# A change to a kernel

A Trainium2 kernel in raw Bass. Each change is traced through the code before it is run; then its result is given, and at the end why.

## The inputs

From the reference program:

~~~python
D_MODEL = 1024
BATCH = 1
SEQ = 256
DEPTH = 2
DEC_BATCH = 1
DEC_SEQ = 32
PAST_LEN = 512
CHUNK = 64
PLE_DIM = 256
MLA_HEADS = 8
NOPE_DIM = 64
ROPE_DIM = 32
V_DIM = 64
Q_LORA = 384
KV_LORA = 256
ROPE_THETA = 10000.0
Q_BLOCK = 128
ATTN_SCALE = (NOPE_DIM + ROPE_DIM) ** -0.5
HG_HEADS = 4
HG_DK = 128
HG_DV = 128
HG_FDIM = HG_HEADS * HG_DK
HG_IDIM = HG_HEADS * HG_DV
HG_BLOCK = 16
N_GROUPS = 4
EXPERTS_PER_GROUP = 8
N_EXPERTS = N_GROUPS * EXPERTS_PER_GROUP
TOP_K = 2
D_EXPERT = 512
MOE_BLOCK = 128
DN_ALPHA = (2 * DEPTH) ** 0.25
DN_BETA = (8 * DEPTH) ** -0.25
EPS = 1e-6
SPLITS = (Q_LORA, KV_LORA, ROPE_DIM, HG_FDIM, HG_FDIM, HG_IDIM, HG_IDIM, D_MODEL, D_MODEL)
D_IN = Q_LORA + KV_LORA + ROPE_DIM + 2 * HG_FDIM + 2 * HG_IDIM + 2 * D_MODEL
kernel_name = 'hybrid_mla_hgrn2_hmoe_stream_step'
~~~

The reference program's inputs, by name, type and shape:

~~~text
x_prompt: float32 [1, 256, 1024]
x_sample: float32 [1, 32, 1024]
p_prompt: float32 [2, 1, 256, 256]
p_sample: float32 [2, 1, 32, 256]
cache_ckv: float32 [2, 1, 512, 256]
cache_krope: float32 [2, 1, 512, 32]
state_hgrn: float32 [2, 1, 4, 128, 128]
ln0_g: float32 [1024]
ln0_b: float32 [1024]
w_in: float32 [2, 1024, 4768]
q_norm: float32 [2, 384]
w_uq: float32 [2, 384, 768]
kv_norm: float32 [2, 256]
w_uk: float32 [2, 256, 8, 64]
w_uv: float32 [2, 256, 8, 64]
hg_lb: float32 [2, 512]
hg_norm: float32 [2, 512]
w_br_a: float32 [2, 512, 1024]
w_br_b: float32 [2, 512, 1024]
w_out: float32 [2, 1024, 1024]
ln1_g: float32 [2, 1024]
ln1_b: float32 [2, 1024]
w_router_group: float32 [2, 1024, 4]
w_router_expert: float32 [2, 1024, 32]
w_e_gate: float32 [2, 32, 1024, 512]
w_e_up: float32 [2, 32, 1024, 512]
w_e_down: float32 [2, 32, 512, 1024]
w_ple: float32 [2, 256, 1024]
w_ple_gate: float32 [2, 1024, 1024]
ln2_g: float32 [2, 1024]
ln2_b: float32 [2, 1024]
~~~

## The kernel

This version passes the check below. Parts that the changes do not touch are left out, as marked.

~~~python
import numpy as np
import concourse.bass as bass
from concourse import mybir
from contextlib import ExitStack
F32 = mybir.dt.float32
I32 = mybir.dt.int32
U32 = mybir.dt.uint32
ALU = mybir.AluOpType
ACT = mybir.ActivationFunctionType
AX = mybir.AxisListType
D = 1024
SEQ, DEC, PAST = 256, 32, 512
DEPTH = 2
# ... lines 14 to 16 left out
QL, KVL = 384, 256
# ... lines 18 to 25 left out
P = 128
NT = [128, 128, 32]
T0 = [0, 128, 256]
# ... lines 29 to 33 left out
RING, SLOT = 8, 2048
ARENA_SLOTS = 10
MASK_SLOT, LB_SLOT, XT_SLOT, LNW_SLOT, ACC_SLOT = range(RING + ARENA_SLOTS, RING + ARENA_SLOTS + 5)
SLOTS = RING + ARENA_SLOTS + 5
QUAD, QUADS, CAP = 4, EXPERTS // 4, 32
MAX_PASS = -(-T // CAP)
RANK0 = 512
C_ID, C_IOTA, C_ROPE, C_TRI, C_ONE, C_MASK = np.cumsum([0, 128, 32, 192, 128, 128]).tolist()
# ... lines 42 to 82 left out
def part_places(t, j):
    at, out = 0, []
# ... lines 85 to 102 left out
MOE_PIECES = [(w, h, e) for w in ("eg", "eu", "ed") for h in range(2) for e in range(QUAD)]
# ... lines 104 to 122 left out
def gated_tensor_jobs():
    out = []
    main, side = 0, 0
    def enter(*jobs):
        nonlocal main
        for job in jobs:
            out.append((job, main % 6))
            main += 1
    def gates(place):
        nonlocal side
        for job in place if type(place) is list else GATE_AT.get(place, []):
            out.append((job, 6 + side % 2))
            side += 1
    for t in range(3):
        for j in range(len(PARTS[t])):
            gates(("A", t, j))
            enter(("A", t, j))
            if turns_before(t, j):
                enter(("oT", t - 1))
        gates(("ks", t))
        enter(("ks", t))
        gates(("o", t))
        enter(("o", t), ("Sn", t))
    enter(*[("bra", f) for f in range(4)])
    gates([("bra", f) for f in range(4, EARLY_BRANCHES)])
    enter(("oT", 2))
    later = [("bra", f) for f in range(EARLY_BRANCHES, FEATURES)] + [("brb", f) for f in range(FEATURES)]
    return out + list(zip(later, (5, 0, 1, 2, 3, 7, 6, 5, 0, 4)))
MIX_JOBS = [(("wo", 0, 2), 0), (("wo", 1, 2), 1), (("wo", 0, 0), 2), (("wo", 1, 0), 3), (("t1", 2, 0), 4), (("t1", 2, 1), 5),
            (("rt", 2), 7), (("t1", 0, 0), 0), (("t1", 0, 1), 1), (("wo", 0, 1), 6), (("rt", 0), 3),
            (("rk", 2), 4), (("rk", 0), 5), (("wo", 1, 1), 2), (("t1", 1, 0), 0), (("t1", 1, 1), 1), (("rt", 1), 3),
            (("pl", 0, 2), 2), (("pg", 0, 2), 5), (("rk", 1), 4), (("XT0", 0), 6), (("XT0", 1), 7), (("cnt",), 3)]
MIX_ORDER = [2, 0, 1]
LEVEL_AT = [sum(LEVELS[0:t]) for t in range(4)]
SUMS_AT = [LEVEL_AT[t] + t for t in range(4)]
BANKS = 8
JOBS = tensor_jobs()
GATED_JOBS = gated_tensor_jobs()
ROWS_QUAD = 4
COMBINE_JOBS = [("C", t, j) for t in range(2) for j in range(2)] + [("C", 2)]
LATE_PLAIN = {1: (1, 0), 2: (1, 1), 3: (0, 0)}
def expert_jobs(g):
# ... lines 165 to 167 left out
    combine = [(job, b) for job, b in zip(COMBINE_JOBS, (7, 0, 1, 2, 3))]
    j = [(("G",), 0)] + ([(("ST0",), 4)] if g == 0 else [])
    if g in LATE_PLAIN:
        j += plain(*LATE_PLAIN[g], 2, 3)
    j += [(("U",), 1)] + (plain(0, 1, 2, 3) if g == 0 else [])
    if g:
# ... lines 174 to 180 stand in the diff
        j += tokens
    return j + [(("ST",), 4)] + rows
class Book:
    def __init__(self):
        self.at = {}
        n, uses = 0, [0] * BANKS
        def enter(key, b):
            nonlocal n
            self.at[key] = (n, b, uses[b])
            n += 1
            uses[b] += 1
        for layer in range(DEPTH):
            for k, job in enumerate(JOBS):
                enter((layer,) + job, k % BANKS)
            for job, b in GATED_JOBS + MIX_JOBS:
                enter((layer,) + job, b)
# ... lines 197 to 202 stand in the diff
        return self.at[key][1]
    def uses(self, key):
        return self.at[key][2]
class Steps:
    def __init__(self, eng, sem):
        self.eng, self.sem, self.n = eng, sem, 0
    def step(self, ins):
        self.n += 1
        ins.then_inc(self.sem, 1)
        self.eng.wait_ge(self.sem, self.n)
# ... lines 213 to 234 left out
    free = [dense[k % RING] for k in range(len(PIECES) - RING, len(PIECES))]
# ... lines 236 to 260 left out
    layer, k = divmod(n, LAYER_PIECES)
# ... lines 262 to 264 left out
def place_pieces():
    slots, signals, fills, before = [], [], [], []
    count, last = [0] * SLOTS, [None] * SLOTS
    dense = list(range(RING))
    for layer in range(DEPTH):
# ... lines 270 to 286 left out
SLOT_OF, SIGNAL_OF, FILLS, BEFORE = place_pieces()
def spare_slots(layer):
    first = layer * LAYER_PIECES + len(PIECES)
    last = {SLOT_OF[first + k]: divmod(k, len(MOE_PIECES)) for k in range(QUADS * len(MOE_PIECES))}
# ... lines 291 to 298 left out
def build(nc, x_prompt, x_sample, p_prompt, p_sample, cache_ckv, cache_krope, state_hgrn,
# ... lines 300 to 305 left out
    with ctx:
        def sb(name, cols, dt=F32):
            return ctx.enter_context(nc.sbuf_tensor(name, [P, cols], dt))
        def sem(name):
            return ctx.enter_context(nc.semaphore(name))
# ... lines 311 to 321 left out
        lnw = sb("lnw", 2 * D)[:, :].rearrange("p (k d) -> p k d", k=2)
# ... lines 323 to 326 left out
        sm = sb("small", 192)
        FIRST_SLOT = 6624
        ARENA = FIRST_SLOT + ARENA_SLOTS * SLOT
        arena = sb("arena", ARENA)
        def carve(start, *shape):
            n = int(np.prod(shape))
            assert start + n <= ARENA
            a = arena[:, start:start + n]
            if len(shape) == 2:
                return a.rearrange("p (a b) -> p a b", a=shape[0])
            if len(shape) == 3:
                return a.rearrange("p (a b c) -> p a b c", a=shape[0], b=shape[1])
            return a
# ... lines 340 to 346 left out
        Y = 4320
# ... lines 348 to 395 left out
        acc = carve(0, 2, D)
        acc_w = carve(0, SLOT)
        acc2 = carve(2 * D, 2 * P)
# ... lines 399 to 409 left out
        hid = carve(5568, 512)
        eh = carve(6080, 512)
        hidT = carve(6080, 4, 128)
# ... lines 413 to 418 stand in the diff
        ln_rows = sb("ln_rows", P)
        more_xeT = lbr[:, 0:1024].rearrange("p (c t) -> p c t", c=8)
        more_hidT = lbr[:, 0:512].rearrange("p (c t) -> p c t", c=4)
# ... lines 422 to 424 left out
        ident = cst[:, C_ID:C_ID + P]
# ... lines 426 to 429 left out
        places = sm[:, 128:160]
        eps_col = sm[:, 0:1]
        ssq = sm[:, 1:4]
        ln_st = sm[:, 4:16]
        ln_mv = sm[:, 16:18]
        ln_rs = sm[:, 18:21]
# ... lines 436 to 441 stand in the diff
        oss = sm[:, 96:108]
        mvs = sm[:, 108:114]
        bend = sm[:, 116:128]
        banks = [ctx.enter_context(nc.psum_tensor(f"bank{b}", [P, 512], F32)) for b in range(BANKS)]
# ... lines 446 to 450 left out
        bank_emptied = [sem(f"bank_emptied{b}") for b in range(BANKS)]
# ... lines 452 to 457 left out
        ln_rows_out = sem("ln_rows_out")
# ... lines 459 to 464 left out
        stored = sem("stored")
# ... lines 466 to 469 left out
        ln_var = sem("ln_var")
        ln_rstd = sem("ln_rstd")
        ln_out = sem("ln_out")
# ... lines 473 to 506 left out
        more_chosen = sem("more_chosen")
        more_weights = sem("more_weights")
        more_matmuls = sem("more_matmuls")
# ... lines 510 to 515 stand in the diff
        def job_read(eng, key):
            eng.wait_ge(bank_emptied[book.bank(key)], book.uses(key) + 1)
        def emptied(ins, key):
            return ins.then_inc(bank_emptied[book.bank(key)], 1)
        def bank(key):
            return banks[book.bank(key)]
        def further_passes(eng, layer, turn, body, each_pass=None):
# ... lines 523 to 587 left out
        def _(sp):
            def wait_used(n):
# ... lines 590 to 595 left out
                if h == 0:
                    order = ("eg", "eu", "ed").index(w) + 1
                    sp.wait_ge(halves_used, 3 * (QUADS * layer + quad) + order)
                else:
                    job_done(sp, (layer, "moe", quad) + dict(eg=("G",), eu=("U",), ed=("Y", 1))[w])
            def load(n, c, cols, src):
                await_slot(n)
                dst = slot(n)[:, 0:c * cols].rearrange("p (c n) -> p c n", c=c)
                sp.dma_start(dst, src).then_inc(ring_full[SLOT_OF[n]], 16)
            def await_slot(n):
                layer, k = divmod(n, LAYER_PIECES)
                i = SLOT_OF[n]
                if i >= RING and (BEFORE[n] is None or BEFORE[n] < layer * LAYER_PIECES):
# ... lines 609 to 612 left out
                    elif i == LNW_SLOT:
                        sp.wait_ge(ln_out, 3 * (2 * layer + 1) + 3)
                    else:
                        sp.wait_ge(mg_out, FEATURES * (layer + 1))
                        sp.wait_ge(stored, 16 * 8 * (layer + 1))
                elif BEFORE[n] is not None:
                    wait_used(BEFORE[n])
            def load_x(t):
                src = x_prompt[0, T0[t]:T0[t] + P, :] if t < 2 else x_sample[0]
                sp.dma_start(x[0:NT[t], t, :], src).then_inc(x_in[t], 16)
            load_x(0)
            sp.dma_start(lnw[:, 0, :], ln0_g.partition_broadcast(P)).then_inc(ln0_in, 16)
            sp.dma_start(lnw[:, 1, :], ln0_b.partition_broadcast(P)).then_inc(ln0_in, 16)
            sp.dma_start(ident, consts[:, C_ID:C_ID + P]).then_inc(ident_in, 16)
            for layer in range(DEPTH):
# ... lines 628 to 636 left out
                def load_blocks(ks):
                    for c in range(2):
                        if c == 0:
                            sp.wait_ge(block_used, layer + 1)
                        else:
                            sp.wait_ge(halves_used, 3 * QUADS * layer + 1)
                        for k in ks:
# ... lines 644 to 647 left out
                            sp.dma_start(slot(n)[:, D * c:D * c + D], src).then_inc(ring_full[SLOT_OF[n]], 16)
                def load_last(ks):
                    for c in range(2):
                        for k in ks:
# ... lines 652 to 657 left out
                            sp.dma_start(slot(n)[:, D * c:D * c + D], src).then_inc(last_full if c else ring_full[SLOT_OF[n]], 16)
                early_pieces = ARENA_SLOTS + 3
                for key in PIECES:
# ... lines 661 to 665 left out
                    if layer and key == ("uq", 0):
                        wait_used(MASKS_GONE)
                        sp.dma_start(cst_c[:, C_MASK:C_END], consts[:, C_MASK:C_END]).then_inc(consts_in, 16)
# ... lines 669 to 671 left out
                    if n == RING // 2:
                        sp.dma_start(cst_c[:, C_ID + P:C_END], consts[:, C_ID + P:C_END]).then_inc(consts_in, 16)
# ... lines 674 to 693 left out
                def load_rows():
                    g_rows = ln2_g[layer].rearrange("(c n) -> c n", c=8)
                    b_rows = ln2_b[layer].rearrange("(c n) -> c n", c=8)
                    sp.dma_start(ln_rows[0:8, :], g_rows).then_inc(ln_rows_in, 16)
                    for a, b in ((0, 4), (4, 6), (6, 7), (7, 8)):
                        sp.dma_start(ln_rows[8 + a:8 + b, :], b_rows[a:b, :]).then_inc(ln_rows_in, 16)
                ks = [k for k in range(QUADS * len(MOE_PIECES)) if in_blocks(layer * LAYER_PIECES + len(PIECES) + k)]
                assert ks == list(range(ks[0], ks[0] + QUAD)) and ks[0] >= early_pieces
                def load_unit(k):
# ... lines 703 to 712 left out
                    to = ring[:, i * SLOT:(i + 2) * SLOT] if i < RING else carve(FIRST_SLOT + (i - RING) * SLOT, 2 * SLOT)
                    src = experts[w][g * QUAD + e:g * QUAD + e + 1, :, :, :].rearrange("e p h n -> p e (h n)")
                    sp.dma_start(to.unsqueeze(1), src).then_inc(ring_full[i], 16)
                for k in range(early_pieces, QUADS * len(MOE_PIECES) - QUAD):
# ... lines 717 to 720 left out
                            load_unit(k)
                    elif k not in ks:
                        load_expert(k)
# ... lines 724 to 729 stand in the diff
            pool.wait_ge(zeroed, 1)
            pool.memset(eps_col, EPS).then_inc(eps_set, 1)
            def load_ln(k, g_row, b_row):
                pool.wait_ge(ln_out, 3 * k)
                pool.dma_start(lnw[:, 0, :], g_row.partition_broadcast(P)).then_inc(lnw_in, 16)
                pool.dma_start(lnw[:, 1, :], b_row.partition_broadcast(P)).then_inc(lnw_in, 16)
            for layer in range(DEPTH):
                if layer:
                    pool.wait_ge(ln_out, 3 * (1 + 2 * layer))
# ... lines 739 to 750 left out
                for t in range(3):
                    job_read(pool, (layer, "kv", t))
                    dst = ckv_p[layer, 0, T0[t]:T0[t] + P, :] if t < 2 else ckv_s[layer, 0]
                    pool.dma_start(dst, ckv[0:NT[t], t, :]).then_inc(stored, 16)
                    pool.wait_ge(kr_out, 3 * layer + t + 1)
                    dst = krope_p[layer, 0, T0[t]:T0[t] + P, :] if t < 2 else krope_s[layer, 0]
                    pool.dma_start(dst, krp[0:NT[t], t, NOPE:QK]).then_inc(stored, 16)
# ... lines 758 to 766 left out
                pool.wait_ge(stored, 16 * (8 * layer + 6))
# ... lines 768 to 771 left out
                for i in range(2):
                    job_read(pool, (layer, "Sn", 1 + i))
                    dst = (state_p if i == 0 else state_s)[layer, 0].rearrange("h k v -> k h v")
                    pool.dma_start(dst, state[i][:, :, :]).then_inc(stored, 16)
                job_read(pool, (layer, "oT", 2))
                pool.dma_start(pT[:, :, 0:SEQ], p_prompt[layer]).then_inc(ple_in, 16)
                pool.dma_start(pT[:, :, SEQ:T], p_sample[layer]).then_inc(ple_in, 16)
# ... lines 779 to 789 stand in the diff
                if book.uses(key):
                    pe.wait_ge(bank_emptied[book.bank(key)], book.uses(key))
                return bank(key)
            def arrived(n):
                pe.wait_ge(ring_full[SIGNAL_OF[n]], 16 * FILLS[n])
            def done(ins, n=1):
                return ins.then_inc(matmuls_done, n)
            def mm(out, lhsT, rhs, first, last):
                return pe.matmul(out, lhsT, rhs, start=first, stop=last, skip_group_check=True)
            def project(layer, key, tiles, lhs, width, names, blocks=4, turned=None, ready=None):
# ... lines 800 to 802 left out
                for t in tiles:
                    b = open_bank((layer,) + key + (t,))
                    k = 0
                    for n in ns:
                        w = slot(n)[:, 0:blocks * width].rearrange("p (c n) -> p c n", c=blocks)
                        for c in range(blocks):
# ... lines 809 to 812 left out
                            first, last = k == 0, k == blocks * len(ns) - 1
# ... lines 814 to 836 left out
            def transposes(layer, key, parts, wait=None):
# ... lines 838 to 846 left out
            for layer in range(DEPTH):
                def turn_tile(name, norms, t):
                    for h in range(2):
                        if t == 0 and h == 0:
                            pe.wait_ge(x_half, 2 * layer + 1)
                        else:
                            pe.wait_ge(ln_out, norms + t + 1)
# ... lines 854 to 985 left out
                for i in range(3):
                    tiles = (2 * i, 2 * i + 1) if i < 2 else (4,)
                    parts = []
# ... lines 989 to 1010 left out
                def level_products(t, j):
# ... lines 1012 to 1016 left out
                    for k, at, width in part_places(t, j):
                        for h in range(HH):
                            to = slice(at + h * width, at + (h + 1) * width)
# ... lines 1020 to 1082 left out
                def turn_mixed(t):
                    for h in range(2):
                        if t == 1 and h == 0:
                            pe.wait_ge(x_half, 2 * layer + 2)
                        else:
                            pe.wait_ge(ln_out, ln_place(2 * layer + 1, t))
# ... lines 1089 to 1145 left out
                b = open_bank((layer, "cnt"))
                for t in range(3):
                    ins = mm(b[0:1, 0:32], ones[0:NT[t], 0:1], route[0:NT[t], t, :], t == 0, t == 2)
                done(ins)
                def combine_sample(b, choice=selT, rows=ye, first=True):
                    for j in range(2):
# ... lines 1152 to 1161 stand in the diff
                def end_sums(key):
                    for j in range(2):
                        job_read(pe, key("Y", j))
                        done(mm(bank(key("C", 0, j))[:, :], selT[:, T0[0]:T0[0] + P], ye[j], False, True))
                    for j in range(2):
                        done(mm(bank(key("C", 1, j))[:, :], selT[:, T0[1]:T0[1] + P], ye[j], False, True))
                    done(combine_sample(bank(key("C", 2)), first=False))
                def gather(keys):
                    for h in range(2):
                        b = open_bank(keys[h])
                        for t in range(3):
                            for c in range(4):
                                k = 4 * h + c
                                ins = mm(b[:, c * P:(c + 1) * P], x[0:NT[t], t, k * P:k * P + P], sel[0:NT[t], t, :],
                                         t + c == 0, t == 2)
                        done(ins)
                def transpose_choice(key):
                    b = open_bank(key)
# ... lines 1180 to 1222 left out
                for g in range(QUADS):
                    key = lambda *k: (layer, "moe", g) + k
                    tokens = [key("XT", h) for h in range(2)]
                    def first_layer(name, m):
                        b = open_bank(key(name))
                        for h in range(2):
                            if name == "G":
                                job_read(pe, (layer, "XT0", h) if g == 0 else (layer, "moe", g - 1, "XT", h))
# ... lines 1231 to 1233 left out
                            for c in range(4):
                                for e in range(QUAD):
                                    ins = mm(b[32 * e:32 * e + 32, :], xeT[:, 4 * h + c, 32 * e:32 * e + 32],
# ... lines 1237 to 1241 left out
                        done(ins)
                    first_layer("G", 0)
                    if g == QUADS - 1:
                        for job in COMBINE_JOBS + [("Y", 0), ("Y", 1), ("XT", 0), ("XT", 1), ("ST",)]:
# ... lines 1246 to 1251 stand in the diff
                    if g in LATE_PLAIN:
                        plain(*LATE_PLAIN[g])
                    first_layer("U", 1)
                    if g == 0:
                        plain(0, 1)
                    elif g < QUADS - 1:
                        pe.wait_ge(sel_out, QUADS * layer + 2 + g)
                        gather(tokens)
                    job_read(pe, key("U"))
                    b = open_bank(key("hT"))
# ... lines 1262 to 1270 stand in the diff
                        for n in ns:
                            arrived(n)
                        for c in range(2):
                            if g == QUADS - 1 and h == 1 and c == 1:
                                pe.wait_ge(last_full, 16 * QUAD * (layer + 1))
                            for j in range(2):
                                for e in range(QUAD):
                                    ins = mm(ys[j][32 * e:32 * e + 32, :], hidT[:, 2 * h + c, 32 * e:32 * e + 32],
                                             slot(ns[e])[:, c * D + 512 * j:c * D + 512 * j + 512], h + c == 0, h + c == 2)
                                if h == 1 and c == 1:
                                    done(ins)
# ... lines 1282 to 1285 left out
                    job_read(pe, (layer, "ST0") if g == 0 else (layer, "moe", g - 1, "ST"))
# ... lines 1287 to 1289 left out
                    for k in (("Y", 0), ("Y", 1)):
                        job_read(pe, key(*k))
                    for t in range(2):
                        for j in range(2):
                            b = open_bank(key("C", t, j))
                            done(mm(b[:, :], selT[:, T0[t]:T0[t] + P], ye[j], True, True))
                    done(combine_sample(open_bank(key("C", 2))))
# ... lines 1297 to 1301 left out
                    if g == ROWS_QUAD:
                        pe.wait_ge(ln_rows_in, 16 * 5 * (layer + 1))
                        for i in range(4):
                            b = open_bank(key("LN", i))
                            for c in range(4):
# ... lines 1307 to 1312 stand in the diff
            step = steps.step
            def rstd(cols, inp, scale, n, signal):
                step(act.activation(cols, inp, ACT.Ln, bias=eps_col[0:n], scale=scale))
                act.activation(cols, cols, ACT.Exp, scale=-0.5).then_inc(signal, 1)
            def layer_norm(k, tiles=range(3)):
                for t in tiles:
                    act.wait_ge(ln_var, ln_place(k, t))
                    n = NT[t]
                    rstd(ln_rs[0:n, t:t + 1], mvs[0:n, 2 * t + 1:2 * t + 2], 1.0, n, ln_rstd)
            def read_x(key_name, layer, t, halves):
                for h in halves:
# ... lines 1324 to 1326 left out
                    emptied(act.copy(xT[:, 4 * h:4 * h + 4, T0[t]:T0[t] + NT[t]], src), key)
            def norm_and_turn(k, layer, behind_first=None):
                for t in range(3):
                    layer_norm(k, (t,))
                    if layer < DEPTH:
                        read_x("tx", layer, t, (0, 1))
                    if t == 0 and behind_first:
                        behind_first()
# ... lines 1335 to 1341 left out
            for layer in range(DEPTH):
                for name, width, cols, junk in (("cq", QL, ssq, 0), ("kv", KVL, ssk, QL)):
                    for t in range(3):
# ... lines 1345 to 1347 left out
                        row = bank(key)[0:n, 0:width]
                        if t == 2:
                            row = q[0:n, t, junk:junk + width]
# ... lines 1351 to 1480 left out
                def decays(t, k):
                    at = LEVEL_AT[t] + k
                    if k:
                        act.wait_ge(tree_out, LEVEL_AT[3] * layer + at)
                    else:
                        act.wait_ge(lf_out, 2 * (layer + 1))
                    if at >= 2:
                        act.wait_ge(level_out, LEVEL_AT[3] * layer + at - 1)
# ... lines 1489 to 1594 left out
                def scale_sample():
                    for j in range(2):
                        for e in range(4):
                            to = scaled_s[DEC * e:DEC * e + DEC, P * j:P * j + P]
# ... lines 1599 to 1601 left out
                            else:
                                to = to.rearrange("q (p c) -> q p c", c=8)
# ... lines 1604 to 1606 left out
                for g in range(QUADS):
# ... lines 1608 to 1618 left out
                    elif g < QUADS - 1:
                        read_tokens((layer, "moe", g, "XT", 0))
                    key = (layer, "moe", g, "hT")
                    job_done(act, key)
                    emptied(act.copy(hidT[:, :, :], bank(key)[:, :].rearrange("p (c t) -> p c t", c=4)), key)
                    key = (layer, "moe", g, "Y", 0)
                    job_done(act, key)
                    emptied(act.copy(ye[0], bank(key)[:, :]), key)
                    if g == 0:
                        plain_gate(1, 2)
                        read_tokens((layer, "moe", g, "XT", 0))
                    if g < QUADS - 1:
# ... lines 1631 to 1636 stand in the diff
                            job_done(act, key)
                            emptied(act.copy(early[:, 512 * i:512 * i + 512], bank(key)[:, :]), key)
                        job_read(act, key)
                        act.sem_inc(ln_rows_out, 1)
                def move_sample():
                    key = (layer, "moe", QUADS - 1, "C", 2)
                    job_done(act, key)
                    for e in range(4):
                        quarter = bank(key)[DEC * e:DEC * e + DEC, 0:2 * P]
# ... lines 1646 to 1652 stand in the diff
            step = steps.step
            def half_stats(t, src, h):
                return dve.bn_stats(ln_st[0:NT[t], 6 * h:6 * h + 6], src[0:NT[t], 512 * h:512 * h + 512])
            def layer_norm(k, t, src, first_half=None):
                half_stats(t, src, 0)
                step(half_stats(t, src, 1))
                normalize(k, t, src, first_half)
            def normalize(k, t, src, first_half=None, summed=None):
                n, at = NT[t], ln_place(k, t)
                dve.bn_aggr(mvs[0:n, 2 * t:2 * t + 2], ln_st[0:n, :]).then_inc(ln_var, 1)
                if at == 3 * k + 1:
                    if k == 0:
                        dve.wait_ge(ln0_in, 32)
                    elif k % 2:
                        dve.wait_ge(lnw_in, 16 * (k + 1))
                    else:
# ... lines 1669 to 1689 stand in the diff
                    key = (layer, key_name, t, 1)
                    job_done(dve, key)
                    n = NT[t]
                    src = transposed(bank(key), t)
                    emptied(dve.tensor_copy(dst[:, 4:8, T0[t]:T0[t] + n], src), key)
            def rope(dst, src, n, t, heads):
# ... lines 1696 to 1698 left out
                dve.tensor_tensor(turned[:, :, 0:16], src[:, :, 16:32], bcast(sn[:, 0:16], 1, heads), ALU.mult)
                step(dve.tensor_tensor(turned[:, :, 16:32], src[:, :, 0:16], bcast(sn[:, 16:32], 1, heads), ALU.mult))
                step(dve.tensor_tensor(rtmp[0:n, 0:heads, 32:64], src, cs, ALU.mult))
                return dve.tensor_tensor(dst, turned, rtmp[0:n, 0:heads, 32:64], ALU.add)
# ... lines 1703 to 1710 left out
            for layer in range(DEPTH):
                dve.wait_ge(rows_in, 80 * (layer + 1))
                dve.wait_ge(zeroed, 3 * layer + 3)
                for t in range(3):
# ... lines 1715 to 1717 left out
                    row = bank(key)[0:n, 0:QL] if t < 2 else q[0:n, t, 0:QL]
                    emptied(dve.scalar_tensor_tensor(cq[0:n, t, :], row, ssq[0:n, t:t + 1],
                                                     qn_row[0:n, :], ALU.mult, ALU.mult), key)
                for t in range(3):
# ... lines 1722 to 1725 left out
                    rope(krp[0:n, t:t + 1, NOPE:QK], b[0:n, KVL:KVL + 32].unsqueeze(1), n, t, 1).then_inc(kr_out, 1)
# ... lines 1727 to 1729 left out
                if layer == 1:
                    dve.wait_ge(lb_in, 16)
                    dve.tensor_tensor(ln_lb, lb_rows[:, 1, :], lb_rows[:, 0, :], ALU.subtract).then_inc(lb_v, 1)
# ... lines 1733 to 1755 left out
                if layer == 1:
                    for i in range(2):
                        z = lf[:, 2 * i:2 * i + 2, :]
                        dve.wait_ge(f_add, i + 1)
                        dve.tensor_tensor(z, z, fw[:, 2 * i:2 * i + 2, :], ALU.add).then_inc(lf_out, 1)
# ... lines 1761 to 1789 left out
                for i in range(2):
                    nkeys = P * (i + 1)
                    per = 512 // nkeys
                    for n in range(HEADS // per):
# ... lines 1794 to 1797 left out
                        dve.tensor_scalar(nb[:, hs], mx[:, hs], -SCALE, None, ALU.mult).then_inc(nmax, 1)
                    for n in range(HEADS // per):
# ... lines 1800 to 1803 left out
                        dve.tensor_tensor(pr, pr, bcast(prec[:, hs], 2, nkeys), ALU.mult).then_inc(prob_out, 1)
# ... lines 1805 to 1810 left out
                for r in range(2):
# ... lines 1812 to 1815 left out
                    dve.tensor_scalar(nb[:, r:r + 1], mx[:, 2 * r:2 * r + 1], -SCALE, None, ALU.mult).then_inc(nmax, 1)
                for r in range(2):
# ... lines 1818 to 1825 left out
                    dve.tensor_scalar(pr, pr, prec[:, r:r + 1], None, ALU.mult).then_inc(prob_s_out, 1)
# ... lines 1827 to 1829 left out
                def longer_sums(t, k):
# ... lines 1831 to 1833 left out
                    last = (1 << k) - 1
# ... lines 1835 to 1839 left out
                    dve.tensor_tensor(p_right, p_right, bcast(p_left[:, :, :, last], 3, 1 << k), ALU.add).then_inc(tree_out, 1)
                def products(t, k):
                    q_right = halves(hqT[:, :, now(t)], k)[1]
                    to = decayed_q(t, k).rearrange("p h (b i) -> p h b i", i=1 << k)
# ... lines 1844 to 1877 left out
                def whole_products(t):
# ... lines 1879 to 1883 left out
                    dve.tensor_tensor(ksufT[:, :, 0:n], ksufT[:, :, 0:n], hk[:, :, now(t)], ALU.mult).then_inc(ksuf_out, 1)
# ... lines 1885 to 1890 left out
                for t in range(3):
# ... lines 1892 to 1905 left out
                    dve.tensor_tensor(osb[0:n, :], osb[0:n, :], hg[0:n, t, :], ALU.mult).then_inc(o_out, 1)
# ... lines 1907 to 1928 left out
                for f in range(FEATURES):
# ... lines 1930 to 1934 left out
                    dve.tensor_tensor(mT[:, f, :], mT[:, f, :], gate_b[f], ALU.add).then_inc(mg_out, 1)
# ... lines 1936 to 1944 left out
                def route_tile(t):
# ... lines 1946 to 1966 left out
                    dve.scalar_tensor_tensor(route[0:n, t, :], iota[0:n, :], r[:, 41:42], oh[:, 0:32],
                                             ALU.is_equal, ALU.add).then_inc(route_out, 1)
                    dve.tensor_scalar(oh[:, 32:64], iota[0:n, :], r[:, 41:42], None, ALU.is_equal)
                    dve.tensor_scalar(r[:, 17:18], r[:, 0:1], -1.0, None, ALU.mult)
                    dve.tensor_scalar(r[:, 42:43], r[:, 24:25], -1.0, None, ALU.mult).then_inc(route_e, 1)
# ... lines 1972 to 2027 left out
                weigh(slice(0, QUAD)).then_inc(selw_out, 1)
# ... lines 2029 to 2079 left out
                def more(g, n):
# ... lines 2081 to 2089 left out
                    dve.tensor_tensor(hid[:, :], more_eh, banks[4][:, :], ALU.mult).then_inc(more_read, 1)
# ... lines 2091 to 2101 left out
                    dve.tensor_tensor(a, a, banks[4][:, 0:2 * P], ALU.add).then_inc(more_read, 1)
                    dve.wait_ge(more_read, n * 5 + 5)
                gated(0, 2)
                for g in range(QUADS):
# ... lines 2106 to 2120 left out
                    key = (layer, "moe", g, "U")
                    job_done(dve, key)
                    emptied(dve.tensor_tensor(hid[:, :], eh[:, :], bank(key)[:, :], ALU.mult), key)
                    if g == 0:
                        gated(0, 1)
                    elif g < QUADS - 1:
                        read_tokens((layer, "moe", g, "XT", 1))
                    key = (layer, "moe", g, "Y", 1)
# ... lines 2129 to 2134 left out
                    if g < QUADS - 1:
                        for job in COMBINE_JOBS:
                            add_job(g, job)
                        if g == max(LATE_PLAIN) + 1:
# ... lines 2139 to 2151 stand in the diff
          'w_ple_gate', 'ln2_g', 'ln2_b']
_OUTS = [(1, SEQ, D), (1, DEC, D), (DEPTH, 1, SEQ, KVL), (DEPTH, 1, SEQ, ROPE), (DEPTH, 1, HH, DK, DK),
         (DEPTH, 1, DEC, KVL), (DEPTH, 1, DEC, ROPE), (DEPTH, 1, HH, DK, DK)]
def kernel(**inputs):
# ... lines 2156 to 2164 left out
    for n in ("p_prompt", "p_sample"):
        rows = arrays[f"in_{n}"]
        arrays[f"in_{n}"] = np.ascontiguousarray(rows.reshape(DEPTH, rows.shape[2], P, 2).transpose(0, 2, 3, 1))
    arrays["in_cache_krope"] = np.ascontiguousarray(arrays["in_cache_krope"][:, 0].swapaxes(-1, -2))
    arrays["in_hg_lb"] = np.ascontiguousarray(arrays["in_hg_lb"].reshape(DEPTH, HH, P).transpose(2, 0, 1))
# ... lines 2170 to 2178 left out
~~~

## The check

Each version is built for the chip and then run in the instruction-level simulator with its race detector on. The run must end, and the outputs must be finite and agree with the reference within bounds. A version can fail by a data race, a semaphore race, a deadlock, NaN or inf, wrong values, a read of memory that it has not written, or a refusal by the build. The simulator fills memory that was never written with NaN and refuses most reads of bytes that still belong to an earlier tile. The race detector takes semaphore waits and drains, with what follows from them, as order. Queue order serves between TensorE's matmuls and transposes, except in the row-tile case below; on another engine it does not order a compute instruction's write after an earlier compute instruction's read, whatever the distance. It also counts as data races, when nothing orders them, two engines on one PSUM bank and 32-partition quadrant, reads included; two matmuls from different row tiles of one tiling mode into one bank and quadrant; and two Pool instructions in which different Q7 cores both read or both write the same 16 partitions, the cores being counted from each operand's start partition. A wait on an engine's compute instruction covers its earlier compute instructions. Most reads of SBUF or PSUM bytes last written under another tensor's name are refused, padding included.

## Change 1, to the kernel above

~~~diff
--- before.py
+++ after.py
@@ -174,7 +174,7 @@
         j += tokens
     j += [(("hT",), 4)]
     if g == QUADS - 1:
-        return j + [(("Y", 0), 2), (("Y", 1), 3)] + [(job, b) for job, b in zip(COMBINE_JOBS, (0, 1, 5, 6, 7))]
+        return j + [(("Y", 0), 2), (("Y", 1), 3)] + [(job, b) for job, b in zip(COMBINE_JOBS, (5, 6, 7, 0, 1))]
     rows = [(("LN", i), b) for i, b in enumerate((5, 6, 7, 5))] if g == ROWS_QUAD else []
     j += [(("Y", 0), 5), (("Y", 1), 6)] + (plain(1, 2, 1, 2) if g == 0 else []) + combine
     if not g:
@@ -197,6 +197,7 @@
             for g in range(QUADS):
                 for job, b in expert_jobs(g):
                     enter((layer,) + job if job[0] in ("pl", "pg", "ST0") else (layer, "moe", g) + job, b)
+        enter((DEPTH - 1, "last"), 4)
     def number(self, key):
         return self.at[key][0] + 1
     def bank(self, key):
@@ -413,6 +414,7 @@
         ye = [hid, eh]
         acc_s = carve(4544, D)
         scaled_s = carve(3072, 2 * P)
+        rows_s = carve(3072, 2, 2 * P)
         arena_w = [carve(FIRST_SLOT + i * SLOT, SLOT) for i in range(ARENA_SLOTS)]
         cst_c = cst[:, :]
         counts = sb("counts", 16, I32)
@@ -436,6 +438,7 @@
         ln_nm = sm[:, 21:24]
         ssk = sm[:, 24:27]
         mx = sm[:, 32:48]
+        st_s = sm[:, 32:38]
         nb = sm[:, 48:64]
         psum_ = sm[:, 64:80]
         prec = sm[:, 80:96]
@@ -510,6 +513,13 @@
         more_gated = sem("more_gated")
         sample_scaled = sem("sample_scaled")
         more_read = sem("more_read")
+        rows_s_out = sem("rows_s_out")
+        stats_s_out = sem("stats_s_out")
+        centred = sem("centred")
+        scaled_out = sem("scaled_out")
+        y_first = sem("y_first")
+        y_second = sem("y_second")
+        y_sample_out = sem("y_sample_out")
         block = ctx.enter_context(nc.Block())
         def job_done(eng, key):
             eng.wait_ge(matmuls_done, book.number(key))
@@ -724,6 +734,16 @@
                     if k == (ROWS_QUAD - 1) * len(MOE_PIECES):
                         load_rows()
                 load_last(range(QUADS * len(MOE_PIECES) - QUAD, QUADS * len(MOE_PIECES)))
+            sp.wait_ge(y_sample_out, 1)
+            quarters = y_sample[0].rearrange("q (j e n) -> e q j n", j=2, e=4)
+            for e in range(4):
+                src = acc2[DEC * e:DEC * e + DEC, :].rearrange("q (j n) -> q j n", j=2)
+                sp.dma_start(quarters[e], src).then_inc(stored, 16)
+            for h in range(2):
+                sp.wait_ge(y_second, h + 1)
+                cols = slice(512 * h, 512 * h + 512)
+                sp.dma_start(y_prompt[0, P:2 * P, cols], x[:, 1, cols]).then_inc(stored, 16)
+            sp.wait_ge(stored, 16 * (8 * DEPTH + 7))
         @block.gpsimd
         def _(pool):
             pool.memset(sm[:, :], 0.0).then_inc(zeroed, 1)
@@ -779,11 +799,14 @@
                 job_read(pool, (layer, "bra", 3))
                 load_ln(1 + 2 * layer, ln1_g[layer], ln1_b[layer])
                 pool.wait_ge(stored, 16 * 8 * (layer + 1))
-            for t in range(3):
-                pool.wait_ge(ln_out, 3 * 2 * DEPTH + t + 1)
-                dst = y_prompt[0, T0[t]:T0[t] + P, :] if t < 2 else y_sample[0]
-                pool.dma_start(dst, x[0:NT[t], t, :]).then_inc(stored, 16)
-            pool.wait_ge(stored, 16 * (8 * DEPTH + 3))
+            pool.wait_ge(centred, 1)
+            pool.wait_ge(ln_rstd, 3 * 2 * DEPTH + 1)
+            pool.tensor_scalar(x[:, 0, :], acc[:, 0, :], ln_rs[:, 0:1], None, ALU.mult).then_inc(scaled_out, 1)
+            pool.wait_ge(scaled_out, 1)
+            pool.tensor_tensor(x[:, 0, :], x[:, 0, :], lnw[:, 1, :], ALU.add).then_inc(y_first, 1)
+            pool.wait_ge(y_first, 1)
+            pool.dma_start(y_prompt[0, 0:P, :], x[:, 0, :]).then_inc(stored, 16)
+            pool.wait_ge(stored, 16 * (8 * DEPTH + 7))
         @block.tensor
         def _(pe):
             def open_bank(key):
@@ -1152,10 +1175,10 @@
                         for e in range(4):
                             ins = mm(b[DEC * e:DEC * e + DEC, P * j:P * j + P], choice[:, T0[2]:T], rows[j][:, P * e:P * e + P], first, True)
                     return ins
-                def begin_sums(key):
-                    for job in COMBINE_JOBS:
+                def begin_sums(key, jobs):
+                    for job in jobs:
                         job_read(pe, (layer, "moe", QUADS - 2) + job)
-                    for job in COMBINE_JOBS:
+                    for job in jobs:
                         b = open_bank(key(*job))
                         a = acc2 if job[1] == 2 else sums(layer, job[1], job[2])
                         mm(b[:, 0:2 * P if job[1] == 2 else 512], ident, a, True, False)
@@ -1246,6 +1269,7 @@
                             job_read(pe, (layer, "moe", g - 1) + job)
                         job_read(pe, key("G"))
                         further_passes(pe, layer, turn, more)
+                        begin_sums(key, COMBINE_JOBS[0:4])
                     if g == 0:
                         pe.wait_ge(selw_out, QUADS * layer + 1)
                         transpose_choice((layer, "ST0"))
@@ -1262,9 +1286,9 @@
                     for c in range(4):
                         ins = pe.transpose(b[:, c * P:(c + 1) * P], hid[:, c:DE:4], ident)
                     done(ins)
+                    if g == QUADS - 1:
+                        begin_sums(key, COMBINE_JOBS[4:5])
                     job_read(pe, key("hT"))
-                    if g == QUADS - 1:
-                        begin_sums(key)
                     ys = [open_bank(key("Y", j)) for j in range(2)]
                     for h in range(2):
                         ns = [first + len(MOE_PIECES) * g + 16 + 4 * h + e for e in range(QUAD)]
@@ -1307,6 +1331,12 @@
                                 pick = ident[0:16, 4 * i + c:4 * i + c + 1].broadcast_to([16, P])
                                 ins = mm(b[:, P * c:P * c + P], pick, ln_rows[0:16, :], True, True)
                             done(ins)
+            pe.wait_ge(stats_s_out, 1)
+            b = open_bank((DEPTH - 1, "last"))
+            for e in range(4):
+                quarter = ident[:, DEC * e:DEC * e + DEC].unsqueeze(1).broadcast_to([P, 4, DEC])
+                ins = mm(b[:, 6 * e:6 * e + 6], quarter, st_s, True, True)
+            done(ins)
         @block.scalar
         def _(act):
             steps = Steps(act, act_step)
@@ -1631,6 +1661,14 @@
                         read_choice((layer, "moe", g, "ST"))
                     if g == max(LATE_PLAIN):
                         scale_sample()
+                    if g == ROWS_QUAD + 2 and layer == DEPTH - 1:
+                        job_read(act, (layer, "moe", ROWS_QUAD + 1, "Y", 1))
+                        for k in range(2):
+                            for e in range(4):
+                                to = rows_s[DEC * e:DEC * e + DEC, k, :].rearrange("p (j n) -> p j n", j=2)
+                                row = lnw[DEC * e:DEC * e + DEC, k, :].rearrange("p (j e n) -> p e j n", j=2, e=4)[:, e]
+                                ins = act.copy(to, row)
+                        ins.then_inc(rows_s_out, 1)
                     if g == ROWS_QUAD:
                         for i in range(4):
                             key = (layer, "moe", g, "LN", i)
@@ -1646,7 +1684,11 @@
                         rows = acc_s[0:DEC, :].rearrange("p (j e n) -> p j e n", j=2, e=4)[:, :, e, :]
                         ins = act.copy(rows, quarter.rearrange("p (j n) -> p j n", j=2))
                     emptied(ins, key)
-                norm_and_turn(2 + 2 * layer, layer + 1, move_sample)
+                if layer < DEPTH - 1:
+                    norm_and_turn(2 + 2 * layer, layer + 1, move_sample)
+            for i, t in enumerate((0, 2, 1)):
+                act.wait_ge(ln_var, 3 * 2 * DEPTH + i + 1)
+                rstd(ln_rs[:, t:t + 1], mvs[:, 2 * t + 1:2 * t + 2], 1.0, P, ln_rstd)
         @block.vector
         def _(dve):
             steps = Steps(dve, vec_step)
@@ -1669,21 +1711,27 @@
                         dve.wait_ge(ln_rows_out, k // 2)
                 dve.wait_ge(ln_var, at)
                 parts = [slice(0, 512), slice(512, 1024)] if first_half or summed else [slice(0, 1024)]
-                for cols in parts:
+                def centre(cols):
                     row = bank(summed[cols.start // 512])[0:n, :] if summed else src[0:n, cols]
-                    ins = dve.scalar_tensor_tensor(src[0:n, cols], row, mvs[0:n, 2 * t:2 * t + 1], lnw[0:n, 0, cols],
-                                                   ALU.subtract, ALU.mult)
-                step(ins)
+                    return dve.scalar_tensor_tensor(src[0:n, cols], row, mvs[0:n, 2 * t:2 * t + 1], lnw[0:n, 0, cols],
+                                                    ALU.subtract, ALU.mult)
+                def spread(cols):
+                    return dve.scalar_tensor_tensor(x[0:n, t, cols], src[0:n, cols], ln_rs[0:n, t:t + 1], lnw[0:n, 1, cols],
+                                                    ALU.mult, ALU.add)
+                if first_half:
+                    step(centre(parts[0]))
+                    dve.wait_ge(ln_rstd, at)
+                    spread(parts[0]).then_inc(first_half, 1)
+                    step(centre(parts[1]))
+                    ins = spread(parts[1])
+                else:
+                    for cols in parts:
+                        ins = centre(cols)
+                    step(ins)
+                    dve.wait_ge(ln_rstd, at)
+                    ins = spread(slice(0, 1024))
                 for key in summed or []:
                     dve.sem_inc(bank_emptied[book.bank(key)], 1)
-                if not first_half:
-                    parts = [slice(0, 1024)]
-                dve.wait_ge(ln_rstd, at)
-                for cols in parts:
-                    ins = dve.scalar_tensor_tensor(x[0:n, t, cols], src[0:n, cols], ln_rs[0:n, t:t + 1], lnw[0:n, 1, cols],
-                                                   ALU.mult, ALU.add)
-                    if first_half and cols.start == 0:
-                        ins.then_inc(first_half, 1)
                 ins.then_inc(ln_out, 1)
             def read_x(key_name, layer, dst, tiles=range(3)):
                 for t in tiles:
@@ -2139,13 +2187,51 @@
                             dve.wait_ge(sample_scaled, layer + 1)
                             job_read(dve, (layer, "moe", g, "C", 2))
                             step(dve.tensor_tensor(acc2, acc2, scaled_s, ALU.add))
-                    else:
+                    elif layer < DEPTH - 1:
                         norm_sums(0)
                         norm_sums(1)
                     if g == 0:
                         read_tokens((layer, "moe", g, "XT", 1))
-                job_read(dve, (layer, "moe", QUADS - 1, "C", 2))
-                layer_norm(2 + 2 * layer, 2, acc_s)
+                if layer < DEPTH - 1:
+                    job_read(dve, (layer, "moe", QUADS - 1, "C", 2))
+                    layer_norm(2 + 2 * layer, 2, acc_s)
+            sums_of = lambda t, j: (DEPTH - 1, "moe", QUADS - 1, "C", t, j)
+            norms = 3 * 2 * DEPTH
+            def stats_of_tile(t):
+                for j in range(2):
+                    job_done(dve, sums_of(t, j))
+                    ins = dve.bn_stats(ln_st[:, 6 * j:6 * j + 6], bank(sums_of(t, j))[:, :])
+                step(ins)
+            def centre_tile(t):
+                for j in range(2):
+                    cols = slice(512 * j, 512 * j + 512)
+                    ins = dve.scalar_tensor_tensor(acc[:, t, cols], bank(sums_of(t, j))[:, :], mvs[:, 2 * t:2 * t + 1], lnw[:, 0, cols],
+                                                   ALU.subtract, ALU.mult)
+                return ins
+            stats_of_tile(0)
+            dve.bn_aggr(mvs[:, 0:2], ln_st).then_inc(ln_var, 1)
+            dve.wait_ge(ln_var, norms + 1)
+            dve.wait_ge(ln_rows_out, DEPTH)
+            centre_tile(0).then_inc(centred, 1)
+            key = (DEPTH - 1, "moe", QUADS - 1, "C", 2)
+            job_done(dve, key)
+            dve.bn_stats(st_s, bank(key)[:, 0:2 * P]).then_inc(stats_s_out, 1)
+            stats_of_tile(1)
+            gathered = (DEPTH - 1, "last")
+            job_done(dve, gathered)
+            dve.bn_aggr(mvs[:, 4:6], bank(gathered)[:, 0:24]).then_inc(ln_var, 1)
+            dve.bn_aggr(mvs[:, 2:4], ln_st).then_inc(ln_var, 1)
+            dve.wait_ge(ln_var, norms + 3)
+            dve.wait_ge(rows_s_out, 1)
+            step(dve.scalar_tensor_tensor(acc2, bank(key)[:, 0:2 * P], mvs[:, 4:5], rows_s[:, 0, :], ALU.subtract, ALU.mult))
+            dve.wait_ge(ln_rstd, norms + 2)
+            dve.scalar_tensor_tensor(acc2, acc2, ln_rs[:, 2:3], rows_s[:, 1, :], ALU.mult, ALU.add).then_inc(y_sample_out, 1)
+            step(centre_tile(1))
+            dve.wait_ge(ln_rstd, norms + 3)
+            for h in range(2):
+                cols = slice(512 * h, 512 * h + 512)
+                dve.scalar_tensor_tensor(x[:, 1, cols], acc[:, 1, cols], ln_rs[:, 1:2], lnw[:, 1, cols],
+                                         ALU.mult, ALU.add).then_inc(y_second, 1)
 _NAMES = ['x_prompt', 'x_sample', 'p_prompt', 'p_sample', 'cache_ckv', 'cache_krope', 'state_hgrn', 'ln0_g', 'ln0_b',
           'w_in', 'q_norm', 'w_uq', 'kv_norm', 'w_uk', 'w_uv', 'hg_lb', 'hg_norm', 'w_br_a', 'w_br_b', 'w_out',
           'ln1_g', 'ln1_b', 'w_router_group', 'w_router_expert', 'w_e_gate', 'w_e_up', 'w_e_down', 'w_ple',
~~~

### Trace

1. Hunks in order.
 - Last quad's combine banks go from (0,1,5,6,7) to (5,6,7,0,1).
 - Book gains (1,"last") on bank 4.
 - New views: rows_s (arena 3072..3583) and st_s (small 32..37).
 - Seven new semaphores.
 - SP stores y_sample and the second prompt tile; Pool scales, shifts and stores the first.
 - begin_sums takes a job list: four jobs move after further_passes, the fifth goes after hT.
 - PE gains the "last" matmuls.
 - ACT copies rows_s at g = ROWS_QUAD+2 in the last layer, skips norm_and_turn there, and issues three rstd.
 - DVE normalize is reordered, with `sem_inc(bank_emptied…)` now after the spread.
 - DVE gains a separate tail for the last layer.

2. Book. `enter((DEPTH - 1, "last"), 4)` stands outside the layer loop, so it takes the highest number. PE issues it after both layers, so number and issue order agree. Bank 4's previous use is hT of the last quad, which ACT empties by its hidT copy. That closes.

3. The "last" matmuls. quarter is ident columns 32e..32e+31 repeated 4 times, 128 columns, so out[32a+q, 6e..6e+5] = st_s[32e+q]. Four groups give 24 columns, four bn_stats records of 256 columns each. bn_aggr reads one PSUM operand. stats_s_out orders st_s before PE reads it, and job_done orders the bank read. The values are right.

4. Begin_sums in the last quad. C(0,0), C(0,1), C(1,0) and C(1,1) take banks 5, 6, 7 and 0. Bank 0 held G of this quad; `job_read(pe, key("G"))` stands before. Banks 5, 6 and 7 held Y and combine jobs of quad g-1, and the loop of job_reads covers them. C(2) takes bank 1, held by U; `job_read(pe, key("U"))` stands before hT and so before begin_sums(COMBINE_JOBS[4:5]). The start=True matmul precedes the accumulating ones, and no other job opens these banks between. Whether further_passes ends with PE holding the last add of an extra pass lies in left-out lines.

5. The bank change applies to layer 0 too, since `expert_jobs(g)` is called for both layers. Which jobs come next on banks 0 and 1? For layer 1 the Book enters `for k, job in enumerate(JOBS): enter((layer,) + job, k % BANKS)`: job 0 takes bank 0, job 1 takes bank 1. open_bank waits `bank_emptied[b] >= uses`, a count of every earlier use. So job 0 waits until C(1,1) of layer 0 is emptied, and job 1 until C(2) is.

6. Who empties C(2) in layer 0? ACT, in move_sample: `emptied(ins, key)` with key C 2. That runs as behind_first in `norm_and_turn(2 + 2 * layer, layer + 1, move_sample)`. For t = 0 the order in ACT is `layer_norm(k, (0,))`, then `read_x("tx", layer, t, (0, 1))`, then `behind_first()`. With layer = 0 the argument is 1 < DEPTH, so the read is made: ACT waits for the transposes (1,"tx",0,0) and (1,"tx",0,1) before it can reach move_sample.

7. Can PE finish (1,"tx",0,1) without bank 1? tensor_jobs is left out, so its exact order is not printed. But job_done uses one counter, matmuls_done, against the Book's number, so (1,"tx",0,1) counts as done only once every job entered earlier is done. The two halves are two jobs, h = 0 and h = 1, and whichever is later has index at least 1 in JOBS. So waiting for both means jobs 0 and 1 of layer 1 are done, whatever they are. Job 1 sits on bank 1 and needs C(2) emptied. ACT empties it only after that wait.

8. Does any other increment make up the count on bank 1? bank_emptied[1] rises once per read job, and uses counts the same jobs; U and the rest of layer 0's jobs on bank 1 each contribute one. For the old banks C(2) was on 7, and C(0,0), C(0,1) held 0 and 1, emptied by DVE's first norm before ACT's read. The new count on bank 1 stays one short. The cycle is closed: ACT waits for PE's second layer-1 job, PE waits for ACT's move_sample.

9. Bank 0 separately. C(1,1) is emptied in norm_sums(1) through normalize, whose `dve.sem_inc(bank_emptied…)` now comes after `dve.wait_ge(ln_rstd, at)`. For tile 1 that rstd comes from ACT's second pass of norm_and_turn, behind the same read_x. Formerly the sem_inc stood before that wait. So job 0 on bank 0 is also held by ACT, a second cycle: PE job 0, DVE's rstd wait, ACT's read of tx. The Trainium skill notes that engines synchronise only through semaphores, so nothing else releases them.

10. Remaining places. DVE's first tile in layer 0 does proceed: centre half, ln_rstd, spread, x_half; that starts PE at best, which then stops at open_bank. Pool's tail: scaled_out and y_first order its two ops, and `centred` follows the acc write and the ln_rows_out wait, which covers lnw. rows_s is copied after Y 1 of ROWS_QUAD+1, later than scale_sample at g = 3; DVE's acc2 add of scaled_s is at g = 4, before it, and U and Y work of g = 5 on DVE follows that add. SP's stored waits: 8·DEPTH + 7 counts 4 quarter stores, 2 halves and 1 Pool store, which is 7. These all lie in or near the last layer and are not met.

11. Forecast: layer 0 runs to its end, then at the boundary to layer 1 PE blocks opening bank 0 for C(1,1), and would block on bank 1 for C(2), while ACT blocks on the layer-1 transposes. This holds on every schedule, before any tail code runs. A deadlock is expected.

Verdict before the run: it deadlocks (chance of passing: 4 in 100).

### Result

The version was refused by the build.

~~~text
AssertionError: matmul: the stationary operand (lhsT) lowers to [[2656, 128], [0, 4], [1, 32]], which must be a [K, M] pattern with exactly one free dimension (got 3 dims including the partition dim); slice or rearrange lhsT so its free dims merge (the compiler back end: "RHS AP can only have one free dimension")
  line 2262, in kernel: build(nc, *args)
  line 810, in build: @block.tensor
  line 1338, in _: ins = mm(b[:, 6 * e:6 * e + 6], quarter, st_s, True, True)
  line 821, in mm: return pe.matmul(out, lhsT, rhs, start=first, stop=last, skip_group_check=True)
~~~

## Trying a fix

The build stops at the "last" matmuls. `quarter` keeps 128 partitions and two free dimensions, [0, 4] and [1, 32]; a step of 0 cannot merge with a step of 1, while `lhsT` may have one. Step 3 checked the values, not this shape. A repair must still copy each statistics group to all four quadrants. Four plain 32-column identity slices per group, each into its own output quadrant, do so with no new memory. No other printed stationary operand of the change has this shape. Steps 7 and 9 hold as well: C(2) on bank 1 is emptied after ACT's read of layer 1's "tx", and C(1,1) on bank 0 after tile 1's `ln_rstd`. Moving `behind_first` ahead of `read_x`, and the bank signal ahead of the last spread, cuts both cycles.

~~~diff
--- before.py
+++ after.py
@@ -1335,6 +1335,6 @@
             b = open_bank((DEPTH - 1, "last"))
             for e in range(4):
-                quarter = ident[:, DEC * e:DEC * e + DEC].unsqueeze(1).broadcast_to([P, 4, DEC])
-                ins = mm(b[:, 6 * e:6 * e + 6], quarter, st_s, True, True)
+                for a in range(4):
+                    ins = mm(b[DEC * a:DEC * a + DEC, 6 * e:6 * e + 6], ident[:, DEC * e:DEC * e + DEC], st_s, True, True)
             done(ins)
         @block.scalar
@@ -1359,8 +1359,8 @@
                 for t in range(3):
                     layer_norm(k, (t,))
+                    if t == 0 and behind_first:
+                        behind_first()
                     if layer < DEPTH:
                         read_x("tx", layer, t, (0, 1))
-                    if t == 0 and behind_first:
-                        behind_first()
             def logs_and_exps():
                 act.preload_act_table_set("natural_log_exp_and_others")
@@ -1724,13 +1724,15 @@
                     spread(parts[0]).then_inc(first_half, 1)
                     step(centre(parts[1]))
-                    ins = spread(parts[1])
                 else:
                     for cols in parts:
                         ins = centre(cols)
                     step(ins)
+                for key in summed or []:
+                    dve.sem_inc(bank_emptied[book.bank(key)], 1)
+                if first_half:
+                    ins = spread(parts[1])
+                else:
                     dve.wait_ge(ln_rstd, at)
                     ins = spread(slice(0, 1024))
-                for key in summed or []:
-                    dve.sem_inc(bank_emptied[book.bank(key)], 1)
                 ins.then_inc(ln_out, 1)
             def read_x(key_name, layer, dst, tiles=range(3)):
~~~

Each stationary slice now has one free dimension of 32, and sixteen writes fill disjoint quadrants and columns; `done` stays on the last. At the layer boundary ACT empties bank 1 and DVE bank 0 with no wait on layer 1. The early `move_sample` follows only tile 0's rstd, as it did in the last layer before. Left-out lines remain the risk: what PE awaits after `further_passes`, other users of the columns of `rows_s`, and limits on the two-source reads. Chance of passing: 66 in 100.

The patched version stopped with an error in the simulator.

~~~text
RuntimeError: Attempt to update semaphore #150 stored but it's being used by a software dma
~~~

### A second try, on top of the first

The first fault is gone: the version builds, and the simulator runs it until a new error that the refusal had hidden. The message names `stored`, semaphore 150, as in use by a software DMA. Pool raises it with the stores of `ckv`, `krp` and `state`, 8 per layer, and those DMAs have their descriptors made in software on the Pool queue. Change 1 lets SP, whose DMAs are hardware-generated, raise the same semaphore: four quarters of `y_sample` and two halves of the second prompt tile. The kernel above had SP only wait on it. A repair can give SP's six stores a semaphore of their own. SP then waits for 16 * 6 on it, and Pool's last wait counts its own 8 * DEPTH + 1 stores. The other new semaphores are raised by compute engines only.

~~~diff
--- before.py
+++ after.py
@@ -521,4 +521,5 @@
         y_second = sem("y_second")
         y_sample_out = sem("y_sample_out")
+        y_stored = sem("y_stored")
         block = ctx.enter_context(nc.Block())
         def job_done(eng, key):
@@ -739,10 +740,10 @@
             for e in range(4):
                 src = acc2[DEC * e:DEC * e + DEC, :].rearrange("q (j n) -> q j n", j=2)
-                sp.dma_start(quarters[e], src).then_inc(stored, 16)
+                sp.dma_start(quarters[e], src).then_inc(y_stored, 16)
             for h in range(2):
                 sp.wait_ge(y_second, h + 1)
                 cols = slice(512 * h, 512 * h + 512)
-                sp.dma_start(y_prompt[0, P:2 * P, cols], x[:, 1, cols]).then_inc(stored, 16)
-            sp.wait_ge(stored, 16 * (8 * DEPTH + 7))
+                sp.dma_start(y_prompt[0, P:2 * P, cols], x[:, 1, cols]).then_inc(y_stored, 16)
+            sp.wait_ge(y_stored, 16 * 6)
         @block.gpsimd
         def _(pool):
@@ -807,5 +808,5 @@
             pool.wait_ge(y_first, 1)
             pool.dma_start(y_prompt[0, 0:P, :], x[:, 0, :]).then_inc(stored, 16)
-            pool.wait_ge(stored, 16 * (8 * DEPTH + 7))
+            pool.wait_ge(stored, 16 * (8 * DEPTH + 1))
         @block.tensor
         def _(pe):
~~~

`stored` is again raised by Pool alone, 17 times in all, and `y_stored` by SP alone, six times, so each queue waits for the total of its own stores. One more semaphore is taken; number 150 in the message suggests room below 256. SP's stores come at the end, so the layer boundary has likely been passed. What may still show is a race on left-out users of the arena columns of `rows_s`, or wrong values in the tail. Chance of passing: 80 in 100.

The patched version passed the check.

The run confirms that the build accepts the plain identity slices, that the layer boundary is passed and that `y_stored` ends the clash, though not on a chip. The patch cures the refused operand for the check and keeps the whole tail. The moved `behind_first` and bank signals were not tested alone, so the cycles they cut are argued, not shown. The first try also rests on left-out lines: it took it that the other users of the columns of `acc_s` allow the earlier `move_sample`. No other printed place needs mending.

## Why change 1 failed

The rule that decides the refusal comes from the message: a stationary operand is a partition dim and exactly one free dim. Nothing protected these lines before, since the "last" matmuls are new; the kernel's `pick`, broadcast to `[16, P]`, has a zero step too, but one free dim.

The assertion stops the build at e = 0, so no order of events matters.

The runs showed a second fault. The error says that a semaphore in use by a software DMA was to be updated. It does not name the update; that it was SP's is read from the code, and the run with `y_stored` bears it out. The Trainium skill, under "DMA: Bandwidth & Descriptors", says that DMAs issued from GpSimd are software-generated and those from SP hardware-generated. Before the change SP only waited on `stored`, so the two kinds never met on it.

On a chip. The build refuses this version, so no program exists and nothing reaches a chip.

The trace in hindsight. Step 3 went wrong. It worked out the product of the repeated columns and closed with "The values are right". The values were, but it never wrote out the pattern of `quarter`. `.unsqueeze(1).broadcast_to([P, 4, DEC])` prints the three dims.

Step 11, from steps 5 to 9, forecast a deadlock at the layer boundary. As a first failure that was wrong, since the build stops before any run. Both tries carried the lines meant to cut the two cycles, so no run shows whether the boundary would have hung without them.

Step 10 closed the `stored` waits by the sum 7 alone. The sum is right, but it did not ask which queues raise `stored`: Pool's DMAs did already, and the change added SP's. The first try's run stopped on that, and the patched version counts SP's six stores on `y_stored`.

To carry over. When a change adds a matmul whose stationary operand is a broadcast or rearranged view, write out its [step, count] pairs and check that the free dims merge into one, before working out the product. When it adds an increment to an existing semaphore, check also which queues already raise that semaphore, and whether with software DMAs, not only the total.
